# Linear attention with ReLU features over 96 heads, normalised

A Trainium2 kernel in Tile, and a series of changes to it. Each change is traced through the code, then its result is given.

The 96 heads are processed as 12 octets of eight heads, with K, Q and V loaded to bf16 by Pool DMAs into six rotating slots of `ins`, except octet 0's K and V, which SP loads into output buffers. DVE and ACT build masked `kf` and `vo`, PE transposes Q, sums K-V products and key sums into PSUM, forms denominators and numerators, and transposes the numerators back, after which DVE multiplies by `rec` and SP stores the result. PE runs one hardware loop in which round `r` waits for semaphores to reach `r`, while the other engines run unrolled steps. `Order` records the listed reads and writes by key and adds the waits the unrolled engines need; for PE's loop `looped` checks that the waits listed in its call cover the recorded dependences. Each tracked DMA's lane is itself a written key, so tracked DMAs on one lane never overlap.

## The reference

~~~python
import numpy as np
def setup_inputs():
    batch, heads, seq, dim = 8, 12, 512, 64
    return {
        "Q": np.random.randn(batch, heads, seq, dim).astype(np.float32),
        "K": np.random.randn(batch, heads, seq, dim).astype(np.float32),
        "V": np.random.randn(batch, heads, seq, dim).astype(np.float32),
    }
def reference(Q: np.ndarray, K: np.ndarray, V: np.ndarray) -> np.ndarray:
    Q_feat = np.maximum(0, Q)
    K_feat = np.maximum(0, K)
    KV = np.einsum('bhkd,bhkv->bhdv', K_feat, V)
    K_sum = np.sum(K_feat, axis=2)
    numerator = np.einsum('bhqd,bhdv->bhqv', Q_feat, KV)
    denominator = np.einsum('bhqd,bhd->bhq', Q_feat, K_sum)
    return (numerator / (denominator[:, :, :, None] + 1e-10)).astype(np.float32)
import numpy as _np_drawn
_drawn = setup_inputs
def setup_inputs():
    _np_drawn.random.seed(103631162)
    return _drawn()
~~~

## The kernel

This version passes the check below.

~~~python
from contextlib import ExitStack
import concourse.bass as bass
import concourse.tile as tile
from concourse import bass_utils, mybir
from concourse._compat import with_exitstack
class Order:
    def __init__(self, nc, sems):
        self.nc, self.sems = nc, sems
        self.engines = {"dve": nc.vector, "act": nc.scalar, "pool": nc.gpsimd, "sp": nc.sync}
        self.count = {}
        self.done = {}
        self.length = {}
        self.known = {}
        self.at = {}
        self.writer, self.readers = {}, {}
        self.signals = {}
        self.kept = set()
    def needs(self, who, reads, writes):
        found = {}
        def add(x, same):
            if x is not None and (x[0] != who or same):
                found[x[0]] = max(found.get(x[0], 0), x[1])
        for k in reads:
            add(self.writer.get(k), True)
        for k in writes:
            add(self.writer.get(k), True)
            for x in self.readers.get(k, ()):
                add(x, False)
        known = self.known.setdefault(who, {})
        return {x: n for x, n in found.items() if known.get(x, 0) < n}
    def learn(self, who, x, n):
        known = self.known.setdefault(who, {})
        for y, m in ((x, n), *self.at[x, n].items()):
            known[y] = max(known.get(y, 0), m)
    def note(self, who, what, reads, writes, sem, step):
        n = self.length[what] = self.length.get(what, 0) + 1
        self.count[sem] = self.count.get(sem, 0) + step
        self.done[what, n] = (sem, self.count[sem])
        self.signals[sem, self.count[sem]] = (what, n)
        self.at[what, n] = dict(self.known.setdefault(who, {}))
        for k in reads:
            self.readers.setdefault(k, []).append((what, n))
        for k in writes:
            self.writer[k], self.readers[k] = (what, n), []
    def op(self, who, make, reads=(), writes=(), sem=None, dma=None, kept=False):
        engine = self.engines[who]
        waits = []
        assert not self.kept & set(writes)
        if kept:
            self.kept |= set(reads)
        elif dma:
            writes = [*writes, dma]
        todo = self.needs(who, reads, writes)
        while todo:
            x = max(todo, key=lambda y: sum(self.at[y, todo[y]].get(z, 0) >= m for z, m in todo.items()))
            waits.append(self.done[x, todo[x]])
            self.learn(who, x, todo[x])
            todo = self.needs(who, reads, writes)
        for s, value in waits[:-1]:
            engine.wait_ge(self.sems[s], value)
        made = make(engine)
        if waits:
            s, value = waits[-1]
            made.wait_op(self.sems[s], value, "sem-ge")
        if kept:
            made.then_inc(self.sems[dma], 16)
            self.count[dma] = self.count.get(dma, 0) + 16
        elif dma:
            made.then_inc(self.sems[dma], 16)
            self.note(who, dma, reads, writes, dma, 16)
        else:
            made.then_inc(self.sems[sem or who], 1)
            self.note(who, who, reads, writes, sem or who, 1)
    def looped(self, waits, reads, writes):
        for s, value in waits:
            self.learn("pe", *self.signals[s, value])
        left = {x: n for x, n in self.needs("pe", reads, writes).items() if x != "pe"}
        assert not left, left
        self.note("pe", "pe", reads, writes, "pe", 1)
@with_exitstack
def kernel_body(
    ctx: ExitStack,
    tc: tile.TileContext,
    Q: bass.AP,
    K: bass.AP,
    V: bass.AP,
    out: bass.AP,
):
    nc = tc.nc
    B, H, S, D = Q.shape
    assert D == 64
    P = 128
    D1 = D + 1
    D4 = D + 4
    NH = B * H
    R = S * 4 // P
    RQ = S * 8 // P
    U = RQ // 2
    NO = NH // 8
    assert NO * 8 == NH and R == 16 and RQ == 32
    NI = 6
    NOUT = 10
    LANES = 6
    fp32 = mybir.dt.float32
    bf16 = mybir.dt.bfloat16
    Act = mybir.ActivationFunctionType
    Alu = mybir.AluOpType
    sb = ctx.enter_context(tc.tile_pool(name="sb", bufs=1))
    psum = ctx.enter_context(tc.tile_pool(name="psum", bufs=1, space=bass.MemoryType.PSUM))
    def view(X, f):
        return X.rearrange("b h s d -> (b h s d)").rearrange("(n p f) -> n p f", p=P, f=f)
    Qr, Kr, Vr, Or = [view(X, RQ * D) for X in (Q, K, V, out)]
    ident = sb.tile([P, P], bf16, name="ident")
    ident32 = sb.tile([P, P], fp32, name="ident32")
    mask = sb.tile([P, 2, 2], fp32, name="mask")
    mask_h = sb.tile([P, 8, 2], fp32, name="mask_h")
    kf = sb.tile([P, RQ, 2, D], bf16, name="kf")
    vo = sb.tile([P, RQ, 2, D4], bf16, name="vo")
    kvf = sb.tile([P, 8 * 2 * D1], bf16, name="kvd")
    kvd = kvf.rearrange("p (h d) -> p h d", h=8)
    q2 = sb.tile([P, U, P], bf16, name="q2")
    qt = sb.tile([P, U, P], bf16, name="qt")
    ot = sb.tile([P, U, 8, 16], fp32, name="ot_sb")
    own = sb.tile([P, U, 8, 2], fp32, name="own")
    den = sb.tile([P, RQ], fp32, name="den")
    rec = sb.tile([P, RQ], fp32, name="rec")
    ins = {n: sb.tile([P, NI, RQ * D], bf16, name=f"{n}_sb") for n in "qkv"}
    o_sb = [sb.tile([P, RQ, D], fp32, name=f"o_sb{i}") for i in range(NOUT)]
    ps_kv = psum.tile([P, 2, 512], fp32, name="ps_kv")
    ps_den = ps_kv[:, 1, 256:512]
    ps_qt = [psum.tile([P, U // 2, P], bf16, name=f"ps_qt{j}") for j in range(2)]
    ps_x = [psum.tile([P, 1024], fp32, name=f"ps_x{j}") for j in range(2)]
    names = ["dve", "act", "pool", "pe", "q2", "a0", "d0", "d1", "rq", "ev", "t0", "t1", "n0", "n1"]
    lanes = {"pool": [f"gl{i}" for i in range(LANES)], "sp": [f"sl{i}" for i in range(3)], "last": ["el"]}
    sems = {n: tc.alloc_semaphore("s_" + n) for n in names + sum(lanes.values(), [])}
    turn = {n: 0 for n in lanes}
    def lane(who):
        turn[who] += 1
        return lanes[who][(turn[who] - 1) % len(lanes[who])]
    do = Order(nc, sems)
    def kv_src(o):
        if o == 0:
            return (o_sb[0], ("o", 0)), (o_sb[1], ("o", 1))
        return [(ins[n][:, o % NI].rearrange("p (r d) -> p r d", d=D), (n, o % NI)) for n in "kv"]
    def load(n, *octets):
        o, i, m = octets[0], octets[0] % NI, len(octets)
        src = {"q": Qr, "k": Kr, "v": Vr}[n][o:o + m].rearrange("n p f -> p n f")
        do.op("pool", lambda e: e.dma_start(out=ins[n][:, i:i + m], in_=src, single_packet=True),
              writes=[(n, x % NI) for x in octets], dma=lane("pool"))
    def load_two(o):
        if o < NO - 2:
            load("q", o, o + 1)
            load("k", o, o + 1)
            load("v", o)
            load("v", o + 1)
        else:
            for x in (o, o + 1):
                for n in "kqv":
                    load(n, x)
    def prep_k(o, s, halves=(0, 1)):
        src, key = kv_src(o)[0]
        rs = slice(R * halves[0], R * halves[-1] + R)
        do.op("dve", lambda e: e.tensor_scalar(kf[:, rs, s, :], src[:, rs], scalar1=0.0, scalar2=mask[:, 0, s:s + 1],
                                               op0=Alu.max, op1=Alu.mult),
              reads=[key, ("mask", 0)], writes=[("kf", s, j) for j in halves])
    def prep_v(o, t, halves, who, sem=None):
        src, key = kv_src(o)[1]
        rs = slice(R * halves[0], R * halves[-1] + R)
        to, src, m = vo[:, rs, t, 2:D + 2], src[:, rs], mask[:, 1, t:t + 1]
        if who == "act":
            make = lambda e: e.activation(to, src, Act.Copy, scale=m)
        else:
            make = lambda e: e.tensor_scalar(to, src, scalar1=m, scalar2=None, op0=Alu.mult)
        do.op(who, make, reads=[key, ("mask", 1), "vo1"], writes=[("vo", t, j) for j in halves], sem=sem)
    def copy_q(o):
        do.op("dve", lambda e: e.tensor_copy(q2.rearrange("p u f -> p (u f)"), ins["q"][:, o % NI]),
              reads=[("q", o % NI)], writes=["q2"], sem="q2")
    def relu_q(j):
        do.op("act", lambda e: e.activation(qt[:, j * (U // 2):(j + 1) * (U // 2)], ps_qt[j], Act.Relu),
              reads=[("pq", j)], writes=[("qt", j)], sem="rq" if j else None)
    KVD = [("kvd", s, c) for s in range(2) for c in range(2)]
    def evac_kv():
        for s in range(2):
            for c in range(2):
                do.op("act", lambda e: e.copy(
                    kvd[64 * c:64 * c + 64, s:8:2, c * D1:c * D1 + D1].rearrange("p (g t) d -> p g t d", t=2),
                    ps_kv[64 * s:64 * s + 64, :, 0:2 * (D + 2)].rearrange(
                        "p g (t d) -> p g t d", t=2)[:, :, :, c:c + D1]),
                    reads=[("pk", 0), ("pk", 1)], writes=[("kvd", s, c)], sem="ev" if s + c == 2 else None)
    def copy_ot(j, who):
        to, src = ot[:, :, 4 * j:4 * j + 4], ps_x[j].rearrange("p (h u c) -> p u h c", h=4, u=U)
        do.op(who, lambda e: e.copy(to, src) if who == "act" else e.tensor_copy(to, src),
              reads=[("x", j)], writes=[("ot", j)], sem=f"t{j}")
    def own_sums():
        ps = ps_den.rearrange("p (u h c) -> p u (h c)", u=U, h=8)
        do.op("dve", lambda e: e.scalar_tensor_tensor(
            own.rearrange("p u h c -> p u (h c)"), ps, 1e-10,
            mask_h.rearrange("p h c -> p (h c)").unsqueeze(1).to_broadcast([P, U, 16]), op0=Alu.add, op1=Alu.mult),
            reads=["pd", "mask_h"], writes=["own"])
    def reciprocals():
        do.op("dve", lambda e: e.tensor_reduce(
            out=den.rearrange("p (u c) -> p u c", c=2), in_=own.rearrange("p u h c -> p u c h"), op=Alu.add,
            axis=mybir.AxisListType.X), reads=["own"], writes=["den"])
        do.op("dve", lambda e: e.reciprocal(rec, den), reads=["den"], writes=["rec"])
    def norm(o, j):
        i = (o + 2) % NOUT
        rs = slice(16 * j, 16 * j + 16)
        do.op("dve", lambda e: e.tensor_tensor(o_sb[i][:, rs], ps_x[j].rearrange("p (r d) -> p r d", d=D),
                                               rec[:, rs].unsqueeze(2).to_broadcast([P, 16, D]), op=Alu.mult),
              reads=[("x", j), "rec"], writes=[("o", i, j)] if i > 1 else [("o", i, j), ("o", i)], sem=f"n{j}")
    def store(o):
        i = (o + 2) % NOUT
        to, src = Or[o], o_sb[i].rearrange("p r d -> p (r d)")
        keys = [("o", i, h) for h in range(2)]
        keys.append(("k", (NO - 1) % NI))
        do.op("sp", lambda e: e.dma_start(out=to, in_=src), reads=keys,
              dma=lane("sp" if o + NOUT < NO else "last"), kept=o + NOUT >= NO)
    KF = [[("kf", 0, j), ("kf", 1, j), ("vo", 0, j), ("vo", 1, j), "vo1"] for j in range(2)]
    PK = [("pk", 0), ("pk", 1)]
    QT = [("qt", 0), ("qt", 1)]
    OT = [("ot", 0), ("ot", 1)]
    def memset(who, ap, value, key):
        do.op(who, lambda e: e.memset(ap, value), writes=[key] if isinstance(key, (str, tuple)) else key)
    def body():
        for c, X in enumerate((Kr, Vr)):
            do.op("sp", lambda e: e.dma_start(out=o_sb[c].rearrange("p r d -> p (r d)"), in_=X[0]),
                  writes=[("o", c)], dma=lane("sp"))
        load("q", 0)
        memset("pool", ident, 0.0, "ident")
        do.op("pool", lambda e: e.affine_select(out=ident, in_=ident, compare_op=Alu.not_equal, fill=1.0, base=0,
                                                pattern=[[-1, P]], channel_multiplier=1),
              reads=["ident"], writes=["ident"])
        for n in "kqv":
            load(n, 1)
        ones = vo[:, :, :, 1:D4 - 1]
        for c in range(4):
            memset("pool", ones[:, 8 * c:8 * c + 8, :, 0:D + 2:D1], 0.0, "vo1")
        for h in range(4):
            for c in range(4):
                memset("pool", ones[32 * h:32 * h + 32, 8 * c:8 * c + 8, h % 2, 0:D + 2:D1], 1.0, "vo1")
        for h in range(4):
            for t in range(2):
                memset("pool", mask[32 * h:32 * h + 32, 1, t:t + 1], 1.0 if h % 2 == t else 0.0,
                       [("m", h, t), ("mask", 1)])
        setup()
        load_two(2)
        load_two(4)
        begin()
        for o in range(NO):
            step(o)
        for n in lanes["pool"] + lanes["sp"]:
            nc.gpsimd.wait_ge(sems[n], do.count[n])
        nc.gpsimd.drain()
    def setup():
        do.op("dve", lambda e: e.tensor_copy(ident32, ident), reads=["ident"], writes=["ident32"])
        for c in range(2):
            do.op("dve", lambda e: e.tensor_reduce(
                out=mask_h[:, :, c], in_=ident32.rearrange("p (h b) -> p h b", h=8), op=Alu.add,
                axis=mybir.AxisListType.X), reads=["ident32"], writes=[("mh", c), "mask_h"])
        do.op("dve", lambda e: e.tensor_reduce(
            out=mask[:, 0, :], in_=mask_h[:, :, 0].rearrange("p (a s) -> p s a", s=2), op=Alu.add,
            axis=mybir.AxisListType.X), reads=["mask_h"], writes=[("mask", 0)])
        prep_k(0, 0)
        prep_k(0, 1)
        prep_v(0, 1, (0,), "act", "a0")
        prep_v(0, 0, (0, 1), "dve", "d0")
        prep_v(0, 1, (1,), "dve", "d1")
        do.op("dve", lambda e: e.memset(kvf.bitcast(fp32)[:, 0:4 * D1], 0.0), writes=KVD, sem="n0")
        do.op("dve", lambda e: e.memset(kvf.bitcast(fp32)[:, 4 * D1:], 0.0), writes=KVD, sem="n1")
        copy_q(0)
        for who, e, names in (("act", nc.scalar, ("t0", "t1", "rq", "ev")), ("dve", nc.vector, ("n0", "n1"))):
            for n in names:
                e.sem_inc(sems[n], 1)
                do.note(who, who, (), (), n, 1)
    def transposed(r):
        do.looped([("rq", r), ("q2", r)], ["q2", "ident"], [("pq", 0)])
        do.looped([], ["q2", "ident"], [("pq", 1)])
    def summed(r):
        do.looped([("a0", r), ("d0", r)], KF[0], PK + ["pd"])
        do.looped([("d1", r)], KF[1], PK + ["pd"])
    def prepare(o):
        copy_q(o)
        for j in range(2):
            prep_k(o, 0, (j,))
            prep_k(o, 1, (j,))
    def begin():
        transposed(1)
        relu_q(0)
        relu_q(1)
        summed(1)
        evac_kv()
        prep_v(1, 1, (0,), "act", "a0")
        prepare(1)
    def step(i):
        r = i + 2
        more, two = i + 1 < NO, i + 2 < NO
        if more:
            transposed(r)
        do.looped([("ev", r)], [*QT, *KVD], ["pd"])
        own_sums()
        if more:
            prep_v(i + 1, 0, (0, 1), "dve", "d0")
            prep_v(i + 1, 1, (1,), "dve", "d1")
        reciprocals()
        for j in range(2):
            do.looped([(f"n{j}", r)], [*QT, *KVD], [("x", j)])
        copy_ot(0, "act")
        copy_ot(1, "act" if more else "dve")
        if more:
            relu_q(0)
            relu_q(1)
            summed(r)
            evac_kv()
        if two:
            prep_v(i + 2, 1, (0,), "act", "a0")
            prepare(i + 2)
        do.looped([("t0", r), ("t1", r)], [*OT, "ident32"], [("x", 0)])
        do.looped([], [*OT, "ident32"], [("x", 1)])
        for j in range(2):
            norm(i, j)
        if i % 2 == 0 and i + 6 < NO:
            load_two(i + 6)
            if i + 8 == NO:
                for x in range(i):
                    store(x)
        if i + 8 >= NO:
            store(i)
    def products():
        pe = nc.tensor
        def mm(out_, lhsT, rhs):
            return pe.matmul(out_, lhsT, rhs, start=True, stop=True, skip_group_check=True)
        with pe.Fori(0, NO + 2, 1) as r, pe.If(r > 0):
            with pe.If(r < NO + 1):
                pe.wait_ge(sems["rq"], r)
                pe.wait_ge(sems["q2"], r)
                for u in range(U):
                    x = pe.transpose(ps_qt[u // 8][:, u % 8, :], q2[:, u, :], ident)
                    if u % 8 == 7:
                        x.then_inc(sems["pe"], 1)
            with pe.If(r > 1):
                pe.wait_ge(sems["ev"], r)
                for u in range(U):
                    x = mm(ps_den.rearrange("p (u h) -> p u h", u=U)[:, u], qt[:, u, :],
                           kvd[:, :, 0:2 * D1:2 * D1 - 1])
                x.then_inc(sems["pe"], 1)
                q = qt.rearrange("p u (h c) -> p u h c", h=8)
                for h in range(8):
                    if h % 4 == 0:
                        pe.wait_ge(sems[f"n{h // 4}"], r)
                    x = mm(ps_x[h // 4][:, h % 4 * 256:h % 4 * 256 + 256].rearrange("p (u c) -> p u c", u=U),
                           kvd[:, h, 1:2 * D + 1], q[:, :, h, :])
                    if h % 4 == 3:
                        x.then_inc(sems["pe"], 1)
            with pe.If(r < NO + 1):
                for g in range(2):
                    for s in ("a0", "d0") if g == 0 else ("d1",):
                        pe.wait_ge(sems[s], r)
                    for k in range(R):
                        for h in range(2):
                            ps = slice(64 * h, 64 * h + 64)
                            x = pe.matmul(
                                ps_kv[:, h, 0:2 * (D + 2)].rearrange("p (t d) -> p t d", t=2),
                                kf[ps, R * g + k, :, :].rearrange("p s d -> p (s d)"), vo[ps, R * g + k, :, 1:D4 - 1],
                                start=(g + k == 0), stop=(g == 1 and k == R - 1), skip_group_check=True)
                    x.then_inc(sems["pe"], 1)
            with pe.If(r > 1):
                pe.wait_ge(sems["t0"], r)
                pe.wait_ge(sems["t1"], r)
                for u in range(U):
                    x = pe.transpose(ps_x[u // 8][:, u % 8 * P:u % 8 * P + P],
                                     ot[:, u].rearrange("p h c -> p (h c)"), ident32)
                    if u % 8 == 7:
                        x.then_inc(sems["pe"], 1)
    with tc.tile_critical(no_gpsimd_drain=True):
        body()
        products()
    total = nc.sync.to_reg(do.count["el"])
    section, move = nc.cur_bb.bb.instructions[-2:]
    tc.add_manual_dep(move, section.name, mybir.DependencyInfo(mybir.DependencyClass.NoSync,
                                                               mybir.DependencyReason.DATA))
    tc.keep_in_program_order(nc.sync.wait_ge(sems["el"], total))
    tc.keep_in_program_order(nc.sync.sem_inc(sems["pool"], 1))
_INS = ['Q', 'K', 'V']
_OUTS = [((8, 12, 512, 64), 'float32')]
def kernel(**inputs):
    import numpy as _np
    import concourse.bacc as _bacc
    import concourse.tile as _tile
    from concourse import mybir as _mybir
    from concourse.bass_utils import run_bass_kernel_spmd as _run
    nc = _bacc.Bacc("TRN2", target_bir_lowering=False, num_devices=1)
    arrays, args = {}, []
    for name in _INS:
        a = _np.ascontiguousarray(inputs[name])
        if a.dtype.kind in "iu":
            a = a.astype(_np.int64)
        arrays[f"in_{name}_dram"] = a
        args.append(nc.dram_tensor(f"in_{name}_dram", a.shape, _mybir.dt.from_np(a.dtype), kind="ExternalInput").ap())
    for i, (shape, dtype) in enumerate(_OUTS):
        dt = _mybir.dt.from_np(_np.dtype(dtype))
        args.append(nc.dram_tensor(f"out_{i}_dram", shape, dt, kind="ExternalOutput").ap())
    with _tile.TileContext(nc) as tc:
        kernel_body(tc, *args)
    r = _run(nc, [arrays], core_ids=[0])
    got = tuple(r.results[0][f"out_{i}_dram"] for i in range(len(_OUTS)))
    return got[0]
~~~

## The check

Each version is built for the chip and then run in the instruction-level simulator with its race detector on. The run must end, and the outputs must be finite and agree with the reference within bounds. A version can fail by a data race (a PSUM bank conflict among them), a semaphore race, a deadlock, NaN or inf, wrong values, a read of memory that it has not written, or a refusal by the build. The simulator fills memory that was never written with NaN and refuses most reads of bytes that still belong to an earlier tile. Tile gives a tile its slot at its first write; tiles of one tag take their slots in the order in which the code first writes them, while other ready work may be reordered; a deadlock over slots is found when the kernel is built.

## Change 1, to the kernel above

~~~diff
--- before.py
+++ after.py
@@ -268,10 +268,9 @@
         do.op("dve", lambda e: e.memset(kvf.bitcast(fp32)[:, 0:4 * D1], 0.0), writes=KVD, sem="n0")
         do.op("dve", lambda e: e.memset(kvf.bitcast(fp32)[:, 4 * D1:], 0.0), writes=KVD, sem="n1")
         copy_q(0)
-        for who, e, names in (("act", nc.scalar, ("t0", "t1", "rq", "ev")), ("dve", nc.vector, ("n0", "n1"))):
-            for n in names:
-                e.sem_inc(sems[n], 1)
-                do.note(who, who, (), (), n, 1)
+        for n in ("t0", "t1", "rq", "ev", "n0", "n1"):
+            nc.scalar.sem_inc(sems[n], 1)
+            do.note("act", "act", (), (), n, 1)
     def transposed(r):
         do.looped([("rq", r), ("q2", r)], ["q2", "ident"], [("pq", 0)])
         do.looped([], ["q2", "ident"], [("pq", 1)])
~~~

The starting increments of `n0` and `n1` move from the vector engine to the scalar engine, so all six are issued and noted under `act`. Two things are to be checked: whether PE's waits on `n0` and `n1` at `r` = 2 can pass only after both `kvf` memsets, and whether increments of `n0` and `n1` from two engines reach each value in the order `Order` records.

PE reaches `pe.wait_ge(sems[f"n{h // 4}"], r)` first at `r` = 2. Until then `n0` and `n1` each get two increments, one from a memset and one starting increment; the third comes from `norm(0, j)`, which needs PE's later work of that round. Reaching 2 takes both increments in either order, so PE passes only after both memsets.

Both memsets carry `writes=KVD`. For the second one, `add(self.writer.get(k), True)` finds the first, recorded as `n0` at 1, so the second memset waits on DVE for `n0` >= 1. The new `nc.scalar.sem_inc(sems[n], 1)` has no wait. The only ACT work before it, other starting increments apart, is `prep_v(0, 1, (0,), "act", "a0")`, which waits on SP and Pool and never on DVE.

ACT can therefore raise `n0` from 0 to 1 while the first memset is unfinished, and the second memset passes on the wrong increment. This is a semaphore race. The memsets cover disjoint halves of `kvf`, so a chip's data would be unharmed; the rule on ambiguous waits is what breaks.

Verdict: it fails with a semaphore race.

Result: the version failed with a semaphore race.

~~~text
SemaphoreRace: DVE (I-145) waits for semaphore $112 s_n0 >= 1, which can be met by DVE (I-144) (incremented it to 1) and also by Activation (I-151) (incremented it to 2): on hardware the wait may pass after either.
~~~

## Change 2, to the kernel above

~~~diff
--- before.py
+++ after.py
@@ -157,12 +157,12 @@
             for x in (o, o + 1):
                 for n in "kqv":
                     load(n, x)
-    def prep_k(o, s, halves=(0, 1)):
+    def prep_k(o, s, halves=(0, 1), after=()):
         src, key = kv_src(o)[0]
         rs = slice(R * halves[0], R * halves[-1] + R)
         do.op("dve", lambda e: e.tensor_scalar(kf[:, rs, s, :], src[:, rs], scalar1=0.0, scalar2=mask[:, 0, s:s + 1],
                                                op0=Alu.max, op1=Alu.mult),
-              reads=[key, ("mask", 0)], writes=[("kf", s, j) for j in halves])
+              reads=[key, ("mask", 0), *after], writes=[("kf", s, j) for j in halves])
     def prep_v(o, t, halves, who, sem=None):
         src, key = kv_src(o)[1]
         rs = slice(R * halves[0], R * halves[-1] + R)
@@ -282,7 +282,7 @@
         copy_q(o)
         for j in range(2):
             prep_k(o, 0, (j,))
-            prep_k(o, 1, (j,))
+            prep_k(o, 1, (j,), ["rec"] if j == 0 else [])
     def begin():
         transposed(1)
         relu_q(0)
~~~

In `prepare`, the first-half `prep_k` for `s` = 1 now lists `rec` among its reads. Two things are to be checked: whether the DVE wait this adds names a count that an already issued `reciprocals` reaches without needing later work, and whether `norm` is still ordered behind the write of `rec` once `Order` counts that write as already known to DVE.

`prepare(1)` in `begin` runs before any write of `rec`, so `self.writer.get(k)` is `None` there and no wait is added. `prepare(i + 2)` runs in steps 0 to 9, each time after `reciprocals()` of the same step. That reciprocal is recorded on semaphore `dve`, which only DVE instructions raise. The added wait names its count, and the reciprocal stands ahead of this `prep_k` in the DVE stream, needing only `den`. No later work is required, so no circle forms.

After the wait, `learn` sets DVE's knowledge of itself to that reciprocal, and `norm` in the same step adds no second wait for `rec`. The Trainium skill's PSUM page says VectorE's queue is strict FIFO: `norm` stands behind a `prep_k` that starts only once the reciprocal's increment has fired. In steps 10 and 11 `two` is false and `prepare` is not called. `norm(10, 0)` then waits for the reciprocal itself, and `norm(11, 0)` waits for PE, whose `t1` wait follows the DVE `copy_ot` issued after the reciprocal.

Verdict: it passes the check.

Result: the version passed the check.

## Change 3, on top of change 2

~~~diff
--- before.py
+++ after.py
@@ -148,7 +148,7 @@
         do.op("pool", lambda e: e.dma_start(out=ins[n][:, i:i + m], in_=src, single_packet=True),
               writes=[(n, x % NI) for x in octets], dma=lane("pool"))
     def load_two(o):
-        if o < NO - 2:
+        if o < NO - 6:
             load("q", o, o + 1)
             load("k", o, o + 1)
             load("v", o)
@@ -162,7 +162,7 @@
         rs = slice(R * halves[0], R * halves[-1] + R)
         do.op("dve", lambda e: e.tensor_scalar(kf[:, rs, s, :], src[:, rs], scalar1=0.0, scalar2=mask[:, 0, s:s + 1],
                                                op0=Alu.max, op1=Alu.mult),
-              reads=[key, ("mask", 0), *after], writes=[("kf", s, j) for j in halves])
+              reads=[key, ("mask", 0)], writes=[("kf", s, j) for j in halves])
     def prep_v(o, t, halves, who, sem=None):
         src, key = kv_src(o)[1]
         rs = slice(R * halves[0], R * halves[-1] + R)
~~~

`load_two` goes over to single-octet loads from octet 6 on, and `prep_k` stops passing `after` into its reads. Two things are to be checked: whether the single loads through the six `gl` lanes wait for their slots' readers and each lane's previous DMA, and whether `norm` itself waits for the `reciprocals` write of `rec` now that `prep_k` does not.

Octets 6 to 11 now take six loads per call, K, Q and V of one octet and then of the next. Four early loads and two paired calls of four come first, so each later call uses `gl0` to `gl5` exactly once, and 30 DMAs give five per lane. Each load names its slot key and, through `writes = [*writes, dma]`, its lane, so it waits for the slot's readers and the lane's previous DMA. At the end of step 0, the V load of octet 7 finds ACT's `a0` >= 2 and DVE's `d1` >= 2 from octet 1; `prep_k(1, ...)` and `copy_q(1)` were noted in `begin`.

`norm` lists `"rec"` in its reads, and the writer is the DVE reciprocal of the same step. The DVE waits in between lead to PE work and to loads, which have seen DVE at most up to `d1`, which precedes `reciprocals()`. So `norm(i, 0)` in steps 0 to 10 waits for the reciprocal's `dve` count. In step 11 it waits for PE, which has waited for `t1` from the DVE `copy_ot` queued behind the reciprocal.

Verdict: it passes the check.

Result: the version passed the check.

## Change 4, on top of change 2

~~~diff
--- before.py
+++ after.py
@@ -148,7 +148,7 @@
         do.op("pool", lambda e: e.dma_start(out=ins[n][:, i:i + m], in_=src, single_packet=True),
               writes=[(n, x % NI) for x in octets], dma=lane("pool"))
     def load_two(o):
-        if o < NO - 2:
+        if o < NO - 6:
             load("q", o, o + 1)
             load("k", o, o + 1)
             load("v", o)
@@ -331,7 +331,6 @@
             return pe.matmul(out_, lhsT, rhs, start=True, stop=True, skip_group_check=True)
         with pe.Fori(0, NO + 2, 1) as r, pe.If(r > 0):
             with pe.If(r < NO + 1):
-                pe.wait_ge(sems["rq"], r)
                 pe.wait_ge(sems["q2"], r)
                 for u in range(U):
                     x = pe.transpose(ps_qt[u // 8][:, u % 8, :], q2[:, u, :], ident)
~~~

PE's loop no longer waits on `rq` before the Q transposes, while `transposed` still records that wait, and single-octet loads begin at octet 6. Two things are to be checked: whether the remaining PE waits order each round's writes of `ps_qt` after the previous `relu_q` reads, and whether the single-octet loads keep every `ins` slot and `gl` lane ordered.

`ps_qt[0]` is one 2048-byte bank, written by PE's transposes for `u` = 0 to 7 and read on ACT by `relu_q(0)`. At `r` = 2 the transposes now wait only for `q2` >= 2. That value comes from `copy_q(1)` on DVE, which waits for its load and for PE's round-1 transposes to finish reading `q2`, never for ACT. In round 1 PE waits for `a0`, `d0` and `d1` at 1; ACT's `a0` is the setup `prep_v`, ahead of `relu_q(0)`. The `ev` wait stands after the transposes.

So PE finishes round 1, DVE completes `copy_q(1)`, and PE writes round 2's Q into `ps_qt[0]` while `relu_q(0)` may still be reading round 1's. `transposed` still learns `("rq", r)`, so the assertion in `looped` sees nothing missing. The Trainium skill's PSUM page calls a TensorE write against a ScalarE read of one bank and quadrant a collision error that returns wrong data.

The single-octet loads are sound: each names its slot and its lane as written keys. The version fails on the unordered `ps_qt[0]` accesses.

Verdict: it fails with a data race.

Result: the version failed with a data race.

~~~text
PsumBankConflict: PSUM bank conflict (core 0): PE WRITE(ps_qt0_88) and the earlier Activation READ(ps_qt0_88) both use PSUM bank 2, partitions 0-31, and nothing orders them: the earlier instruction is Activation instruction #2 and engine PE is only synchronized with Activation instructions through #1. Two engines may not access one 2048-byte PSUM bank within the same 32-partition quadrant at the same time, reads included and whether or not their bytes overlap (here partitions 0-127 on Activation and 0-127 on PE): the bank is one single-ported RAM per partition and the hardware does not arbitrate. On trn2 the NEFF runs to completion and NRT reports TRAINIUM_NC_ERROR_TYPE_PSUM_COLLISION (NRT_EXEC_COMPLETED_WITH_ERR, code 1004), a colliding read can return corrupted data and a colliding Activation or DVE write is mostly dropped; measured for every pairing of a PE write, an Activation read or write and a DVE read or write in one block, clean across quadrants and across banks. Order the two with a semaphore wait, or put them on different banks. (neuron-cc's scheduler fences such pairs, in a pass concourse does not run; Tile serializes the accesses to each PSUM bank.)
[cut]
~~~

## Change 5, on top of change 2

~~~diff
--- before.py
+++ after.py
@@ -125,7 +125,9 @@
     den = sb.tile([P, RQ], fp32, name="den")
     rec = sb.tile([P, RQ], fp32, name="rec")
     ins = {n: sb.tile([P, NI, RQ * D], bf16, name=f"{n}_sb") for n in "qkv"}
-    o_sb = [sb.tile([P, RQ, D], fp32, name=f"o_sb{i}") for i in range(NOUT)]
+    o_all = sb.tile([P, NOUT, RQ * D], fp32, name="o_sb")
+    o_sb = [o_all[:, i].rearrange("p (r d) -> p r d", d=D) for i in range(NOUT)]
+    k_first = o_all[:, 0:2, 0:R * D]
     ps_kv = psum.tile([P, 2, 512], fp32, name="ps_kv")
     ps_den = ps_kv[:, 1, 256:512]
     ps_qt = [psum.tile([P, U // 2, P], bf16, name=f"ps_qt{j}") for j in range(2)]
@@ -140,8 +142,9 @@
     do = Order(nc, sems)
     def kv_src(o):
         if o == 0:
-            return (o_sb[0], ("o", 0)), (o_sb[1], ("o", 1))
-        return [(ins[n][:, o % NI].rearrange("p (r d) -> p r d", d=D), (n, o % NI)) for n in "kv"]
+            return (k_first, [("o", 0), ("o", 1)]), (o_sb[2], [("o", 2)])
+        return (ins["k"][:, o % NI].rearrange("p (j f) -> p j f", j=2), [("k", o % NI)]), (
+            ins["v"][:, o % NI].rearrange("p (r d) -> p r d", d=D), [("v", o % NI)])
     def load(n, *octets):
         o, i, m = octets[0], octets[0] % NI, len(octets)
         src = {"q": Qr, "k": Kr, "v": Vr}[n][o:o + m].rearrange("n p f -> p n f")
@@ -151,27 +154,27 @@
         if o < NO - 2:
             load("q", o, o + 1)
             load("k", o, o + 1)
-            load("v", o)
-            load("v", o + 1)
+            load("v", o, o + 1)
         else:
             for x in (o, o + 1):
                 for n in "kqv":
                     load(n, x)
     def prep_k(o, s, halves=(0, 1), after=()):
-        src, key = kv_src(o)[0]
-        rs = slice(R * halves[0], R * halves[-1] + R)
-        do.op("dve", lambda e: e.tensor_scalar(kf[:, rs, s, :], src[:, rs], scalar1=0.0, scalar2=mask[:, 0, s:s + 1],
-                                               op0=Alu.max, op1=Alu.mult),
-              reads=[key, ("mask", 0), *after], writes=[("kf", s, j) for j in halves])
+        src, keys = kv_src(o)[0]
+        js = slice(halves[0], halves[-1] + 1)
+        to = kf.rearrange("p (j r) s d -> p j r s d", j=2)[:, js, :, s, :]
+        do.op("dve", lambda e: e.tensor_scalar(to, src[:, js].rearrange("p j (r d) -> p j r d", d=D), scalar1=0.0,
+                                               scalar2=mask[:, 0, s:s + 1], op0=Alu.max, op1=Alu.mult),
+              reads=[*keys, ("mask", 0), *after], writes=[("kf", s, j) for j in halves])
     def prep_v(o, t, halves, who, sem=None):
-        src, key = kv_src(o)[1]
+        src, keys = kv_src(o)[1]
         rs = slice(R * halves[0], R * halves[-1] + R)
         to, src, m = vo[:, rs, t, 2:D + 2], src[:, rs], mask[:, 1, t:t + 1]
         if who == "act":
             make = lambda e: e.activation(to, src, Act.Copy, scale=m)
         else:
             make = lambda e: e.tensor_scalar(to, src, scalar1=m, scalar2=None, op0=Alu.mult)
-        do.op(who, make, reads=[key, ("mask", 1), "vo1"], writes=[("vo", t, j) for j in halves], sem=sem)
+        do.op(who, make, reads=[*keys, ("mask", 1), "vo1"], writes=[("vo", t, j) for j in halves], sem=sem)
     def copy_q(o):
         do.op("dve", lambda e: e.tensor_copy(q2.rearrange("p u f -> p (u f)"), ins["q"][:, o % NI]),
               reads=[("q", o % NI)], writes=["q2"], sem="q2")
@@ -222,9 +225,9 @@
     def memset(who, ap, value, key):
         do.op(who, lambda e: e.memset(ap, value), writes=[key] if isinstance(key, (str, tuple)) else key)
     def body():
-        for c, X in enumerate((Kr, Vr)):
-            do.op("sp", lambda e: e.dma_start(out=o_sb[c].rearrange("p r d -> p (r d)"), in_=X[0]),
-                  writes=[("o", c)], dma=lane("sp"))
+        do.op("sp", lambda e: e.dma_start(out=k_first, in_=Kr[0].rearrange("p (j f) -> p j f", j=2)),
+              writes=[("o", 0), ("o", 1)], dma=lane("sp"))
+        do.op("sp", lambda e: e.dma_start(out=o_all[:, 2], in_=Vr[0]), writes=[("o", 2)], dma=lane("sp"))
         load("q", 0)
         memset("pool", ident, 0.0, "ident")
         do.op("pool", lambda e: e.affine_select(out=ident, in_=ident, compare_op=Alu.not_equal, fill=1.0, base=0,
~~~

The output buffers become one tile `o_all`, octet 0's K is split over slots 0 and 1, its V moves to slot 2, and V loads are paired. Two things are to be checked: whether `norm(0, j)`, which writes slot 2 without the key `("o", 2)`, is ordered after all `prep_v` reads of V there, and whether `prep_k`'s new views map `k_first` and `ins` rows onto the right `kf` rows.

Octet 0's V lies in `o_sb[2]` and is read by `prep_v(0, 1, (0,), "act", "a0")` on ACT and by two DVE calls that raise `d0` and `d1`. `norm(0, j)` has `i` = 2 and writes only `("o", 2, j)`, so `Order` derives nothing from `("o", 2)`. It does read `("x", j)`, written by PE's last transposes of round 2. PE's stream passed its waits for `a0`, `d0` and `d1` at 1 in round 1. Every read of V is finished before that PE count exists, and `norm` waits for it.

`k_first` is the first 1024 floats of slots 0 and 1. The SP load puts K element `j*1024 + f` at half `j`, offset `f`, which is row `16*j + f//64`. `prep_k` cuts half `j` into 16 rows of 64, and `kf` viewed as `"p (j r) s d -> p j r s d"` places them at rows `16*j + r`. `ins["k"]` is split with the same `j=2`, so octets 1 to 11 map alike. The load writes both keys, `("o", 0)` and `("o", 1)`, and `prep_k` reads both.

Verdict: it passes the check.

Result: the version passed the check.

## Change 6, on top of change 2

~~~diff
--- before.py
+++ after.py
@@ -151,8 +151,7 @@
         if o < NO - 2:
             load("q", o, o + 1)
             load("k", o, o + 1)
-            load("v", o)
-            load("v", o + 1)
+            load("v", o, o + 1)
         else:
             for x in (o, o + 1):
                 for n in "kqv":
~~~

In the paired branch of `load_two`, the two single-octet V loads become one DMA covering both octets. Two things are to be checked: whether that DMA waits for every ACT and DVE `prep_v` read of both V slots it overwrites, and whether the shifted `gl` lane rotation still makes each load wait for the lane's previous DMA and each consumer wait for the right count.

The paired V load lists `("v", x % NI)` for both octets, and `needs` collects the readers of each. `load_two(6)` at the end of step 0 fills slots 0 and 1. Slot 0 of V has no earlier user, since octet 0's V lives in `o_sb[1]`. Slot 1 was read by ACT's `prep_v(1, 1, (0,), "act", "a0")` in `begin` and by the DVE calls for `d0` and `d1` in step 0, so Pool waits for `a0` >= 2 and `d1` >= 2. `load_two(8)` in step 2 finds octets 2 and 3 read in the same way; the calls for 2 and 4 are first writes.

The loads now number 4 + 4*3 + 6 = 22, so `gl0` to `gl3` carry four DMAs and `gl4`, `gl5` three. The V pairs of octets 2 and 6 are the second and third DMA on `gl0`, with values 32 and 48. Each DMA writes its lane key and so waits for the lane's previous one; 32 cannot appear before the second has landed. Both keys of a pair share one recorded value, which either octet's `prep_v` uses.

Verdict: it passes the check.

Result: the version passed the check.
